# A change to a kernel

A Trainium2 kernel in Tile. Each change is traced through the code before it is run; then its result is given, and at the end why.

## The inputs

From the reference program:

~~~python
D_MODEL = 1024
BATCH = 1
SEQ = 128
DEPTH = 2
DEC_BATCH = 1
DEC_SEQ = 1024
PAST_LEN = 128
GRID_W = 64
N_EVEN = (DEPTH + 1) // 2
N_ODD = DEPTH // 2
CONV_CH = D_MODEL // 2
FOURIER_CH = D_MODEL - CONV_CH
FOURIER_GROUPS = 4
FOURIER_GROUP_CH = FOURIER_CH // FOURIER_GROUPS
SSM_GROUP_CH = 16
SSM_GROUPS = D_MODEL // SSM_GROUP_CH
SSM_STATE = 64
D_FF = ((8 * D_MODEL + 3 * 256 - 1) // (3 * 256)) * 256
N_MOD = 6
RMS_EPS = 1e-6
LAMBDA_RE_MAX = -1e-4
kernel_name = 'bidir_conv_fourier_s5_prefix_dit'
_drawn_inputs = setup_inputs
def setup_inputs(seed: int = 0) -> dict:
    key = jax.random.key(seed)
    ks = jax.random.split(key, 24)
    f32 = jnp.float32
    def nrm(k, shape, s):
        return s * jax.random.normal(k, shape, f32)
    G, P, Hg = SSM_GROUPS, SSM_STATE, SSM_GROUP_CH
    lam_shape = (N_ODD, 2, G, P)
    return {
        'x_prompt': nrm(ks[0], (BATCH, SEQ, D_MODEL), 1.0),
        'x_sample': nrm(ks[1], (DEC_BATCH, DEC_SEQ, D_MODEL), 1.0),
        'state_ssm': nrm(ks[2], (DEC_BATCH, N_ODD, 2, G, P, 2), 0.5),
        'c': nrm(ks[3], (DEC_BATCH, D_MODEL), 1.0),
        'c_ctx': nrm(ks[4], (D_MODEL,), 1.0),
        'w_ada': nrm(ks[5], (DEPTH, D_MODEL, N_MOD * D_MODEL), 0.5 * D_MODEL ** -0.5),
        'b_ada': nrm(ks[6], (DEPTH, N_MOD * D_MODEL), 0.02),
        'norm1_g': 1.0 + nrm(ks[7], (DEPTH, D_MODEL), 0.02),
        'norm2_g': 1.0 + nrm(ks[8], (DEPTH, D_MODEL), 0.02),
        'final_g': 1.0 + nrm(ks[9], (D_MODEL,), 0.02),
        'w_in_mix': nrm(ks[10], (N_EVEN, D_MODEL, 3 * CONV_CH + FOURIER_CH), D_MODEL ** -0.5),
        'w_conv': nrm(ks[11], (N_EVEN, 3, CONV_CH), 3 ** -0.5),
        'w_out_mix': nrm(ks[12], (N_EVEN, CONV_CH + FOURIER_CH, D_MODEL), (CONV_CH + FOURIER_CH) ** -0.5),
        'ssm_lambda_re': -0.5 + nrm(ks[13], lam_shape, 0.01),
        'ssm_lambda_im': math.pi * jnp.arange(P, dtype=f32) + nrm(ks[14], lam_shape, 0.01),
        'ssm_log_step': jax.random.uniform(ks[15], (N_ODD, 2, G), f32, math.log(1e-3), math.log(1e-1)),
        'ssm_b_re': nrm(ks[16], (N_ODD, 2, G, P, Hg), (2 * Hg) ** -0.5),
        'ssm_b_im': nrm(ks[17], (N_ODD, 2, G, P, Hg), (2 * Hg) ** -0.5),
        'ssm_c_re': nrm(ks[18], (N_ODD, 2, G, Hg, P), (2 * P) ** -0.5),
        'ssm_c_im': nrm(ks[19], (N_ODD, 2, G, Hg, P), (2 * P) ** -0.5),
        'ssm_d': nrm(ks[20], (N_ODD, D_MODEL), 1.0),
        'w_glu': nrm(ks[21], (N_ODD, D_MODEL, 2 * D_MODEL), D_MODEL ** -0.5),
        'w_ffn_in': nrm(ks[22], (DEPTH, D_MODEL, 2 * D_FF), D_MODEL ** -0.5),
        'w_ffn_out': nrm(ks[23], (DEPTH, D_FF, D_MODEL), D_FF ** -0.5),
    }
def setup_inputs(seed=0):
    import zlib
    import numpy as np
    out = dict(_drawn_inputs(seed))
    spreads = {}
    factors = {'norm1_g': 2.916,
     'norm2_g': 7.542,
     'final_g': 8.098,
     'ssm_lambda_re': 20.704,
     'ssm_c_re': 21.6,
     'state_ssm': 8.0,
     'ssm_c_im': 8.0}
    for name, (base, spread) in spreads.items():
        noise = np.random.default_rng([zlib.crc32(name.encode()), seed]).standard_normal(out[name].shape)
        drawn = base * np.exp(spread * noise) if base else spread * noise
        out[name] = __import__('jax').numpy.asarray(drawn.astype(out[name].dtype))
    for name, factor in factors.items():
        out[name] = (out[name] * factor).astype(out[name].dtype)
    return out
~~~

## The kernel

This version passes the check below. Parts that the changes do not touch are left out, as marked.

~~~python
import math
from contextlib import ExitStack
import numpy as np
import concourse.bass as bass
import concourse.tile as tile
from concourse import mybir
from concourse.masks import make_identity
from concourse._compat import with_exitstack
F32 = mybir.dt.float32
F32R = mybir.dt.float32r
I32 = mybir.dt.int32
AF = mybir.ActivationFunctionType
OP = mybir.AluOpType
PSUM = bass.MemoryType.PSUM
DRAM = bass.MemoryType.DRAM
D = 1024
NF = D // 128
LAT = 1024
CTX = 128
TOK = LAT + CTX
CW = 384
NCH = TOK // CW
DFF = 2816
NH = DFF // 128
GRID = 64
EPS = 1e-6
T8 = 8
NC_LAT = LAT // T8
NC_CTX = CTX // T8
UW = NC_CTX + 1 + NC_LAT
W = UW + 1
LX = NC_CTX + 1
SLOT = 8 * W
def segs(ch):
    lo, hi = ch * CW, (ch + 1) * CW
    out = []
    if lo < LAT:
        out.append((lo, min(hi, LAT), 0))
    if hi > LAT:
        out.append((max(lo, LAT), hi, 1))
    return out
# ... lines 42 to 49 left out
):
    nc = tc.nc
    V, S, G, PE = nc.vector, nc.scalar, nc.gpsimd, nc.tensor
    uid = [0]
    def nm(p):
        uid[0] += 1
        return f"{p}{uid[0]}"
    const = ctx.enter_context(tc.tile_pool(name="const", bufs=1))
    dram = ctx.enter_context(tc.tile_pool(name="dram", bufs=1, space=DRAM))
    psp = ctx.enter_context(tc.tile_pool(name="psp", bufs=1, space=PSUM))
    wp = ctx.enter_context(tc.tile_pool(name="wp", bufs=2))
    xp = ctx.enter_context(tc.tile_pool(name="xp", bufs=8))
    rqp = ctx.enter_context(tc.tile_pool(name="rqp", bufs=16))
    def bank(p="mm"):
        return psp.tile([128, 512], F32, tag="mm", name=nm(p), bufs=6)
    def aux(p="ax"):
        return psp.tile([128, 512], F32, tag="ax", name=nm(p), bufs=2)
    def xtile(p="x"):
        return xp.tile([128, TOK], F32, tag="x", name=nm(p))
    ident = const.tile([128, 128], F32, name="ident")
    make_identity(nc, ident)
    ones = const.tile([128, 1], F32, name="ones")
    V.memset(ones, 1.0)
    vec_a = const.tile([128, 96], F32, name="vec_a")
    vec_b = const.tile([128, 64], F32, name="vec_b")
    modt = [const.tile([128, 48, 2], F32, name=f"modt{l}") for l in range(2)]
    scale_t = [const.tile([128, 4, 8, 2], F32, name=f"scalet{l}") for l in range(2)]
    cond = const.tile([128, 8, 32], F32, name="cond")
    sel = const.tile([128, 2], F32, name="sel")
    N1, N2, FG, WC = 0, 16, 32, 40
    NVB = 52
    def load_w(src, k0, nk, c0, ncol):
        raw = wp.tile([128, 1024], F32, tag="wraw", name=nm("wraw"))
        r3 = raw[:, :nk * ncol].rearrange("p (k c) -> p k c", k=nk)
        nc.sync.dma_start(r3, src[k0 * 128:(k0 + nk) * 128, c0:c0 + ncol].rearrange("(k p) c -> p k c", p=128))
        hi = wp.tile([128, 1024], F32R, tag="whi", name=nm("whi"))
        lo = wp.tile([128, 1024], F32R, tag="wlo", name=nm("wlo"))
        n = nk * ncol
        S.activation(hi[:, :n], raw[:, :n], AF.Copy)
        V.tensor_sub(lo[:, :n], raw[:, :n], hi[:, :n].bitcast(F32))
        return (hi[:, :n].rearrange("p (k c) -> p k c", k=nk), lo[:, :n].rearrange("p (k c) -> p k c", k=nk))
    def mm3(ps, w, wk, wc, xs, start, stop):
        wh = w[0][:, wk, wc:wc + 128]
        wl = w[1][:, wk, wc:wc + 128]
        PE.matmul(ps, wh, xs[0], start=start, stop=False)
        PE.matmul(ps, wh, xs[1], start=False, stop=False)
        PE.matmul(ps, wl, xs[0], start=False, stop=stop)
    def gemm_tile(w, wc, h, ch):
        ps = bank()
        for k in range(NF):
            mm3(ps[:, :CW], w, k, wc, h[k][ch], k == 0, k == NF - 1)
        return ps[:, :CW]
    class Pools:
        def __init__(self, hp, act, tmp, nt=4, na=24, ns=0):
            self.hp, self.act, self.tmp, self.nt, self.na, self.ns = hp, act, tmp, nt, na, ns
        def a(self, p, dt=F32):
            return self.act.tile([128, CW], dt, tag="a", name=nm(p), bufs=self.na)
        def h(self, p, dt=F32):
            return self.hp.tile([128, CW], dt, tag="h", name=nm(p), bufs=48)
        def s(self, p, dt=F32):
            return self.act.tile([128, CW], dt, tag="s", name=nm(p), bufs=self.ns) if self.ns else self.a(p, dt)
        def t(self, p):
            return self.tmp.tile([128, CW], F32, tag="tmp", name=nm(p), bufs=self.nt)
        def pair(self, p, src, lo_eng=None, alloc=None):
            alloc = alloc or self.h
            hi, lo = alloc(p + "h", F32R), alloc(p + "l", F32R)
            S.activation(hi, src, AF.Copy)
            (lo_eng or V).tensor_sub(lo, src, hi.bitcast(F32))
            return hi, lo
    def rsqrt(v, n):
        i1 = rqp.tile([128, 12], I32, tag="rq", name=nm("rq"))
        i2 = rqp.tile([128, 12], I32, tag="rq", name=nm("rq"))
        a = rqp.tile([128, 12], F32, tag="rq", name=nm("rq"))
        V.tensor_scalar(i1[:, :n], v.bitcast(I32), 1, None, op0=OP.arith_shift_right)
        V.tensor_scalar(i2[:, :n], i1[:, :n], -1.0, 1597463007.0, op0=OP.mult, op1=OP.add)
        y = i2[:, :n].bitcast(F32)
        for _ in range(3):
            V.tensor_mul(a[:, :n], y, y)
            V.scalar_tensor_tensor(a[:, :n], a[:, :n], -0.5, v, op0=OP.mult, op1=OP.mult)
            V.scalar_tensor_tensor(y, a[:, :n], 1.5, y, op0=OP.add, op1=OP.mult)
        return y
    class Norm:
        def __init__(self, alloc):
            self.alloc, self.r, self.sq, self.ssq = alloc, {}, {}, {}
        def add(self, xt, f, ch):
            lo, hi = ch * CW, (ch + 1) * CW
            if f == 0:
                self.ssq[ch] = self.alloc("ssq")
                S.activation(self.ssq[ch], xt[:, lo:hi], AF.Square)
                return
            sq = self.alloc("sq")
            S.activation(sq, xt[:, lo:hi], AF.Square)
            if f < NF - 1:
                G.tensor_add(self.ssq[ch], self.ssq[ch], sq)
            else:
                self.sq[ch] = sq
        def finish(self, ch):
            ps = aux("nst")
            ssq, sq = self.ssq.pop(ch), self.sq.pop(ch)
            for j in range(3):
                for part in (ssq, sq):
                    PE.matmul(ps[:, j:j + 1], part[:, j * 128:(j + 1) * 128], ones, start=part is not sq, stop=part is sq)
            v = rqp.tile([128, 12], F32, tag="rq", name=nm("v"))
            V.tensor_scalar(v[:, :3], ps[:, :3], 1.0 / D, EPS, op0=OP.mult, op1=OP.add)
            self.r[ch] = rsqrt(v[:, :3], 3)
        def scale(self, ch):
            return spread(self.r[ch])
    def spread(r):
        rb = aux("nrb")
        for j in range(3):
            PE.transpose(rb[:, j * 128:(j + 1) * 128], r[:, j:j + 1].to_broadcast([128, 128]), ident)
        return rb
    def modulated(P, rb, ch, xs, l, which, h):
        sc = scale_t[l]
        lo, hi = ch * CW, (ch + 1) * CW
        for f in range(NF):
            t = P.t("t")
            V.tensor_mul(t, xs[f][:, lo:hi], rb[:, :CW])
            for a, b, s in segs(ch):
                S.activation(t[:, a - lo:b - lo], t[:, a - lo:b - lo], AF.Identity,
                             scale=sc[:, which, f, s:s + 1], bias=modt[l][:, 24 * which + f, s:s + 1])
            h[f][ch] = P.pair("h", t, G if f % 2 else V)
    def newh():
        return [[None] * NCH for _ in range(NF)]
    def vectors(P):
        ra = P.t("ra")[:, :128]
        nc.scalar.dma_start(ra[:96], b_ada.rearrange("l (r p) -> (l r) p", p=128))
        pa = aux()
        PE.transpose(pa[:, :96], ra[:96], ident[:96, :96])
        V.tensor_copy(vec_a, pa[:, :96])
        rb = P.t("rb")[:, :128]
        nc.scalar.dma_start(rb[0:8], c.rearrange("o (r p) -> (o r) p", p=128))
        nc.scalar.dma_start(rb[8:16], c_ctx.rearrange("(r p) -> r p", p=128))
        nc.scalar.dma_start(rb[16:32], norm1_g.rearrange("l (r p) -> (l r) p", p=128))
        nc.scalar.dma_start(rb[32:48], norm2_g.rearrange("l (r p) -> (l r) p", p=128))
        nc.scalar.dma_start(rb[48:56], final_g.rearrange("(r p) -> r p", p=128))
        nc.scalar.dma_start(rb[56:68], w_conv.rearrange("o t (r p) -> (o t r) p", p=128))
        pb = aux()
        PE.transpose(pb[:, :68], rb[:68], ident[:68, :68])
        V.tensor_copy(vec_b[:, :NVB], pb[:, 16:68])
        V.memset(cond, 0.0)
        S.activation(cond[:, :, 0:2], pb[:, :16].rearrange("p (s k) -> p k s", s=2), AF.Silu)
        V.memset(sel, 0.0)
        for j in range(4):
            V.tensor_copy(sel[32 * j:32 * j + 2, :], ident[32 * j:32 * j + 2, 32 * j:32 * j + 2])
    def ada_slice(P, l, s, eng=None):
        ps = aux("ada")
        for k in range(8):
            raw = P.s("araw")
            (eng or nc.sync).dma_start(raw, w_ada[l, k * 128:(k + 1) * 128, s * CW:(s + 1) * CW])
            j = k % 4
            PE.matmul(ps[32 * j:32 * j + 32, :CW], cond[:, k, :], raw, start=(k < 4), stop=(k >= 4))
        row = P.t("arow")
        S.activation(row, ps[:, :CW], AF.Copy)
        yield
        po = aux("adat")
        for i in range(3):
            PE.matmul(po[:, 2 * i:2 * i + 2], row[:, 128 * i:128 * i + 128], sel, start=True, stop=True)
        V.tensor_add(modt[l][:, 3 * s:3 * s + 3, :], po[:, :6].rearrange("p (i s) -> p i s", s=2),
                     vec_a[:, 48 * l + 3 * s:48 * l + 3 * s + 3, None].to_broadcast([128, 3, 2]))
    def ada_load(pool, l, s):
        raw = pool.tile([128, 8, 128], F32, tag="araw", name=nm("araw"), bufs=1)
        nc.scalar.dma_start(raw, w_ada[l, :, s * 128:s * 128 + 128].rearrange("(k p) c -> p k c", p=128))
        return raw
    def ada_block(pool, l, s, raw):
        ps = aux("ada")
        for k in range(8):
            j = k % 4
            PE.matmul(ps[32 * j:32 * j + 32, :128], cond[:, k, :], raw[:, k, :], start=(k < 4), stop=(k >= 4))
        row = pool.tile([128, 128], F32, tag="arow", name=nm("arow"), bufs=2)
        S.activation(row, ps[:, :128], AF.Copy)
        yield
        po = aux("adat")
        PE.matmul(po[:, 0:2], row, sel, start=True, stop=True)
        V.tensor_scalar(modt[l][:, s, :], po[:, 0:2], vec_a[:, 48 * l + s:48 * l + s + 1], None, op0=OP.add)
    def ada_scale(l, which):
        V.tensor_scalar(scale_t[l][:, which], modt[l][:, 24 * which + 8:24 * which + 16, :], 1.0, None, op0=OP.add)
        g0 = (N1 if which == 0 else N2) + 8 * l
        V.tensor_mul(scale_t[l][:, which], scale_t[l][:, which],
                     vec_b[:, g0:g0 + 8, None].to_broadcast([128, 8, 2]))
    def gate(l, which, f, s):
        return modt[l][:, 24 * which + 16 + f, s:s + 1]
    sgn_col = const.tile([128, 1], F32, name="sgn_col")
    nc.scalar.dma_start(sgn_col, dft_edge)
    def mixer(P, big, x, h, norm2, hn):
        def bslot(p):
            return big.tile([128, TOK], F32, tag="b", name=nm(p))
        small = P.tmp.tile([128, 256], F32, tag="dsm", name="dsm", bufs=1)
        nc.scalar.dma_start(small, dft_small)
        z = []
        zps = P.tmp.tile([128, 512], F32, tag="zps", name="zps", bufs=1)
        zed = P.tmp.tile([128, 4, 2], F32, tag="zed", name="zed", bufs=1)
        s_l = 1.0 / math.sqrt(LAT * 128)
        def four_in(i):
            w = load_w(w_in_mix[0], 0, NF, 1536 + i * 128, 128)
            ft = bslot("f")
            for ch in range(NCH):
                S.activation(ft[:, ch * CW:(ch + 1) * CW], gemm_tile(w, 0, h, ch), AF.Copy)
            fo = bslot("ff")
            V.tensor_add(fo[:, 1:512], ft[:, 1:512], ft[:, 1023:512:-1])
            V.tensor_copy(fo[:, 0:513:512], ft[:, 0:513:512])
            V.memset(fo[:, 513:514], 0.0)
            V.tensor_sub(fo[:, 514:1025], ft[:, 1:512], ft[:, 1023:512:-1])
            return ft, fo
        def channel_dft(i, ft, fo):
            zt = [P.a("z") for _ in range(3)]
            for g in range(3):
                ps = aux("cd")
                for j in range(3):
                    q = 3 * g + j
                    src = ft[:, LAT:TOK] if q == 8 else fo[:, q * 128 + (q >= 4):q * 128 + 128 + (q >= 4)]
                    PE.matmul(ps[:, j * 128:(j + 1) * 128], src, small[:, 128:256] if 4 <= q < 8 else small[:, 0:128],
                              start=True, stop=True)
                S.activation(zt[g], ps[:, :CW], AF.Copy)
            ps = aux("cd")
            PE.matmul(ps[:, :128], ft[:, LAT:TOK], small[:, 128:256], start=True, stop=True)
            PE.matmul(ps[:, 128:129], small[:, :128], fo[:, 512:513], start=True, stop=True)
            S.activation(zps[:, i * 128:(i + 1) * 128], ps[:, :128], AF.Copy, scale=-1.0)
            S.activation(zed[:, i, 0:1], ps[:, 128:129], AF.Copy, scale=s_l)
            S.activation(zed[:, i, 1:2], ps[:, 128:129], AF.Copy, scale=-s_l)
            z.append([zt[q // 3][:, (q % 3) * 128:(q % 3 + 1) * 128] for q in range(9)])
        def conv_part(i, between):
            wg = load_w(w_in_mix[0], 0, NF, i * 128, 128)
            wv = load_w(w_in_mix[0], 0, NF, 1024 + i * 128, 128)
            qs = []
            for ch in range(NCH):
                gs = P.t("gs")
                S.activation(gs, gemm_tile(wg, 0, h, ch), AF.Copy)
                V.tensor_mul(gs, gs, gemm_tile(wv, 0, h, ch))
                q = P.a("q")
                S.activation(q, gs, AF.Copy, scale=vec_b[:, WC + 4 + i:WC + 5 + i])
                for a, b, s in segs(ch):
                    wd = CTX if s else GRID
                    qv = q[:, a - ch * CW:b - ch * CW].rearrange("p (r w) -> p r w", w=wd)
                    pv = gs[:, a - ch * CW:b - ch * CW].rearrange("p (r w) -> p r w", w=wd)
                    V.scalar_tensor_tensor(qv[:, :, 1:], pv[:, :, :wd - 1], vec_b[:, WC + i:WC + i + 1],
                                           qv[:, :, 1:], op0=OP.mult, op1=OP.add)
                    V.scalar_tensor_tensor(qv[:, :, :wd - 1], pv[:, :, 1:], vec_b[:, WC + 8 + i:WC + 9 + i],
                                           qv[:, :, :wd - 1], op0=OP.mult, op1=OP.add)
                qs.append(q)
            between()
            wo = load_w(w_in_mix[0], 0, NF, 512 + i * 128, 128)
            for ch in range(NCH):
                V.tensor_mul(qs[ch], qs[ch], gemm_tile(wo, 0, h, ch))
            between()
            return qs
        ada = []
        def ada_next():
            if ada:
                next(ada.pop(), None)
            if ns[0] < 16:
                ada.append(ada_slice(P, 0, ns[0], nc.scalar))
                next(ada[0])
                ns[0] += 1
        ns = [6]
# ... lines 305 to 313 left out
        for i in range(1, 4):
            cv.append(conv_part(i, ada_next))
        ada_next()
        ada_scale(0, 1)
        dc = [bslot("dc") for _ in range(4)]
        for half in range(2):
            for m, src in enumerate((dft_cos, dft_sin)):
                nc.scalar.dma_start(dc[2 * m + half][:, :1024].rearrange("p (k c) -> p k c", k=2),
                                    src[half * 256:(half + 1) * 256].rearrange("(k p) c -> p k c", p=128))
        y = newh()
        for i in range(4):
            pc, pn, pp = bank("pc"), bank("pn"), aux("pp")
            for j in range(4):
                PE.matmul(pc, z[i][j], dc[j // 2][:, (j % 2) * 512:(j % 2) * 512 + 512], start=(j == 0), stop=(j == 3))
# ... lines 328 to 335 left out
            for e in range(2):
                S.activation(yf[:, e:512:2], pc[:, e::2], AF.Identity, scale=s_l, bias=zed[:, i, e:e + 1])
            S.activation(yf[:, 512:513], pp[:, 128:129], AF.Identity, scale=s_l, bias=zed[:, i, 0:1])
            V.scalar_tensor_tensor(yf[:, 1023:512:-1], pn[:, 1:], s_l, yf[:, 1:512], op0=OP.mult, op1=OP.add)
            V.scalar_tensor_tensor(yf[:, 0:512], pn, -s_l, yf[:, 0:512], op0=OP.mult, op1=OP.add)
            S.activation(yf[:, LAT:TOK], pp[:, :128], AF.Copy, scale=1.0 / 128)
            for ch in range(NCH):
                y[i][ch] = P.pair("y", cv[i][ch])
            for ch in range(NCH):
                y[4 + i][ch] = P.pair("y", yf[:, ch * CW:(ch + 1) * CW])
        for ch in range(NCH):
            for o in range(NF):
                w = load_w(w_out_mix[0], 0, NF, o * 128, 128)
                update(x, o, ch, gemm_tile(w, 0, y, ch), 0, 0)
                norm2.add(x[o], o, ch)
                if ch and o == 0:
                    norm2.finish(ch - 1)
                if ch and o == 1:
                    modulated(P, norm2.scale(ch - 1), ch - 1, x, 0, 1, hn)
        norm2.finish(NCH - 1)
        modulated(P, norm2.scale(NCH - 1), NCH - 1, x, 0, 1, hn)
    def update(x, o, ch, ps, l, which):
        for a, b, s in segs(ch):
            V.scalar_tensor_tensor(x[o][:, a:b], ps[:, a - ch * CW:b - ch * CW], gate(l, which, o, s),
                                   x[o][:, a:b], op0=OP.mult, op1=OP.add)
    def ffn(P, l, x, h, norm_next, steps=None, nsteps=0, at_end=None, per_chunk=None):
        hid = {}
        done = [0.0, 0.0]
        def pump(work):
            done[0] += work
            while steps is not None and done[1] < nsteps * min(1.0, done[0] / (NH * NCH * 2 * 24 + NH * NF * NCH * 3)):
                done[1] += 1
                next(steps, None)
        def inner(j):
            wg = load_w(w_ffn_in[l], 0, NF, j * 128, 128)
            wu = load_w(w_ffn_in[l], 0, NF, DFF + j * 128, 128)
            hid[j] = []
            for ch in range(NCH):
                sg = P.t("sg")
                S.activation(sg, gemm_tile(wg, 0, h, ch), AF.Silu)
                pump(24)
                V.tensor_mul(sg, sg, gemm_tile(wu, 0, h, ch))
                hid[j].append(P.pair("hid", sg, alloc=P.a))
                pump(24)
# ... lines 380 to 408 left out
    rho = const.tile([128, 64], F32, name="rho")
    e_d = dram.tile([8, 2, 128, 1024], F32, name="e_d")
    f_d = dram.tile([8, 2, 128, 1024], F32, name="f_d")
    t_d = dram.tile([8, 2, 128, 8 * W], F32, name="t_d")
    m_d = dram.tile([8, 16, T8, 8, 128], F32, name="m_d")
    u_d = dram.tile([8, 128, T8, UW], F32, name="u_d")
    yd_d = dram.tile([8, 128, T8, UW], F32, name="yd_d")
    x_d = dram.tile([8, 128, TOK], F32, name="x_d")
    def exp_poly(P, x, n):
        def t(p, dt=F32):
            return P.s(p, dt)[:, :n]
# ... lines 420 to 422 left out
        V.tensor_scalar(k, xc, 1.4426950408889634, 12582912.0, op0=OP.mult, op1=OP.add)
# ... lines 424 to 428 left out
        V.tensor_scalar(p, r, cs[7], None, op0=OP.mult)
# ... lines 430 to 433 left out
        V.tensor_scalar(k, k, 127.0, 8388608.0, op0=OP.add, op1=OP.mult)
        V.tensor_copy(ki, k)
        V.scalar_tensor_tensor(p, p, 1.0, ki.bitcast(F32), op0=OP.add, op1=OP.mult)
        return p
    def sincos(P, a, n):
        def t(p):
            return P.s(p)[:, :n]
# ... lines 441 to 460 left out
        V.tensor_scalar(sn, z, c_s[8], None, op0=OP.mult)
# ... lines 462 to 465 left out
        V.scalar_tensor_tensor(sn, sn, 1.0, r, op0=OP.add, op1=OP.mult)
        V.tensor_scalar(cn, z, c_c[9], None, op0=OP.mult)
# ... lines 468 to 471 left out
        V.tensor_scalar(cn, cn, 1.0, None, op0=OP.add)
        return sn, cn
    def state_layout(dst0, dst1, dup):
        ps = aux("sl")
        PE.transpose(ps[:, :128], dup, ident)
        V.tensor_copy(dst0, ps[0:64, 0:64])
        V.tensor_copy(dst1, ps[64:128, 64:128])
    class Tables:
        def __init__(self, pool):
            def t(n, k):
                return pool.tile([128, k, 64], F32, name=n, bufs=1)
            self.pf = [t("pf0", 10), t("pf1", 10)]
            self.pe = [t("pe0", 8), t("pe1", 8)]
            self.t2 = [t("t20", 8), t("t21", 8)]
            self.w = [t("w0", 1), t("w1", 1)]
        def build(self, P, pool):
            def sm(p, k=1):
                return pool.tile([128, k, 64], F32, tag=p, name=nm(p), bufs=1)
            lam = []
            for i, src in enumerate((ssm_lambda_re, ssm_lambda_im)):
                dup = pool.tile([128, 128], F32, tag="dup", name=nm("dup"), bufs=2)
# ... lines 493 to 562 left out
            yield
    def cmul(dst, a, b, c, d, tmp, op):
        V.tensor_mul(dst, a, b)
        V.tensor_mul(tmp, c, d)
        V.tensor_tensor(dst, dst, tmp, op=op)
    def table_steps(P, pool, tb):
        dcol = pool.tile([64, 32], F32, name="dcol", bufs=1)
        idb = pool.tile([64, 16], F32, name="idb", bufs=1)
# ... lines 571 to 574 left out
        def wt(p):
            return pool.tile([128, CW], F32, tag="wt", name=nm(p), bufs=4)
        def fetch(f):
            raw, nat = [], []
            for i in range(2):
                br = pool.tile([128, 8, 16], F32, tag=f"br{i}", name=nm("br"), bufs=1)
# ... lines 581 to 590 left out
        def prepare(f, raw, nat):
# ... lines 592 to 595 left out
            for i in range(2):
                ctt = pool.tile([128, 8, 16], F32, tag=f"ct{i}", name=nm("ct"), bufs=1)
                S.activation(ctt.rearrange("p g c -> p (g c)"), ps[:, 128 * i:128 * i + 128], AF.Copy)
                ct.append(ctt)
                bb.append(pool.tile([128, 8, 16], F32, tag=f"bb{i}", name=nm("bb"), bufs=1))
# ... lines 601 to 605 left out
        def batch(f, q, ct, bb):
            g0, l0 = 8 * f + 2 * q, 2 * q
            B = [bb[i][:, l0:l0 + 2, :, None].to_broadcast([128, 2, 16, 8]) for i in range(2)]
            C = [ct[i][:, l0:l0 + 2, None, :].to_broadcast([128, 2, 10, 16]) for i in range(2)]
# ... lines 610 to 643 left out
            def level(k):
                n = min(2 ** k, W - 2 ** k)
                o = 2 ** k
                cb = [t2[i][:, :, k:k + 1].to_broadcast([128, 2, n]) for i in range(2)]
                tmp = P.s("tm")[:, :2 * n].rearrange("p (g c) -> p g c", g=2)
                cmul(tt[0][:, :, o:o + n], tt[0][:, :, 0:n], cb[0], tt[1][:, :, 0:n], cb[1], tmp, OP.subtract)
                cmul(tt[1][:, :, o:o + n], tt[1][:, :, 0:n], cb[0], tt[0][:, :, 0:n], cb[1], tmp, OP.add)
# ... lines 651 to 691 left out
        raw, ns, ada = ada_load(pool, 1, 0), 0, []
# ... lines 693 to 709 left out
    class S5In:
        def __init__(self, pool, x, norm):
            self.pool, self.x, self.norm = pool, x, norm
            self.us = [pool.tile([128, SLOT], F32, tag=tag, name=nm("u"), bufs=S5.BUFS[tag])[:, :T8 * UW]
                       .rearrange("p (t c) -> p t c", t=T8) for tag in ("D", "D", "D", "D", "re", "re", "re", "tp")]
            for f in range(NF):
                self.last = G.memset(self.us[f][:, :, NC_CTX:LX], 0.0)
        def chunk(self, ch, then=None):
            lo, hi = ch * CW, (ch + 1) * CW
            rb = self.norm.scale(ch)
            for f in range(NF):
                t = self.pool.tile([128, CW], F32, tag="t", name=nm("t"), bufs=4)
# ... lines 722 to 731 left out
    class S5:
        def __init__(self, pool, x):
            self.pools, self.x = [pool], x
            self.st, self.e, self.tab, self.u, self.m, self.d0, self.zp = {}, {}, {}, {}, {}, {}, {}
            self.smask = pool.tile([128, W], F32, name="smask", bufs=1)
            G.memset(self.smask, 1.0)
            G.memset(self.smask[:, 0:1], 0.0)
            G.memset(self.smask[0:64, LX:LX + 1], 0.0)
            G.memset(self.smask[64:128, NC_LAT + 1:NC_LAT + 2], 0.0)
            for f in range(2):
                self.load_t(f)
            self.decay(0)
        def begin(self, P, pool):
            self.P = P
            self.pools.append(pool)
            self.fin = [P.tmp.tile([128, 64], F32, name=f"fin{i}", bufs=1) for i in range(2)]
            self.fz = [[P.tmp.tile([128, 1024], F32, name=f"fz{d}{i}", bufs=1) for i in range(2)] for d in range(2)]
            self.load_e(0)
        def states(self):
            P = self.P
            self.h0 = [P.tmp.tile([128, 2, 64], F32, name=f"h0{i}", bufs=1) for i in range(2)]
# ... lines 753 to 766 left out
        BUFS = {"U": 3, "T": 4, "d0": 2, "D": 4, "re": 3, "tp": 1, "yz": 4}
        def t(self, tag, p):
            return self.pools[tag in ("U", "yz")].tile([128, SLOT], F32, tag=tag, name=nm(p),
                                                                         bufs=self.BUFS[tag])
        @staticmethod
        def g3(t, w=W):
            return t[:, :8 * w].rearrange("p (g c) -> p g c", g=8)
        def load_e(self, f):
            e = []
            for i in range(2):
                et = wp.tile([128, 1024], F32, tag=("wraw", "whi")[i], name=nm("E"))
                nc.sync.dma_start(et, e_d[f, i])
                e.append(et)
            self.e[f] = e
        def load_t(self, f):
            tt = []
            for i in range(2):
                ttt = self.t("T", "T")
                nc.sync.dma_start(ttt, t_d[f, i])
                tt.append(ttt)
            self.tab[f] = tt
        def load_in(self, f):
            u = self.t("U", "U")
            nc.sync.dma_start(self.g3(u, UW), bass.AP(tensor=u_d.tensor, offset=u_d[f].offset,
                                                      ap=[[UW, 128], [16 * T8 * UW, 8], [1, UW]]))
            self.u[f] = self.g3(u, UW)
        def load_out(self, f):
            m = wp.tile([128, 1024], F32, tag="wlo", name=nm("M"))
            nc.sync.dma_start(m, m_d[f].rearrange("c t g n -> (c t) (g n)"))
            for d in range(2):
                for i in range(2):
                    nc.sync.dma_start(self.fz[d][i][64 * d:64 * d + 64], f_d[f, i, 64 * d:64 * d + 64])
            self.m[f] = m
        def decay(self, f):
            d0 = self.t("d0", "d0")
            for g in range(8):
                S.activation(self.g3(d0)[:, g, :], self.smask, AF.Copy, scale=rho[:, 8 * f + g:8 * f + g + 1])
            self.d0[f] = d0
# ... lines 805 to 822 left out
        def rot(self, tt, a, b, op_re, op_im):
            re, tmp = self.t("re", "re"), self.t("tp", "tp")
            V.tensor_mul(re, tt[0], a)
            V.tensor_mul(tmp, tt[1], b)
            V.tensor_tensor(re, re, tmp, op=op_re)
            V.tensor_mul(b, tt[0], b)
            V.tensor_mul(a, tt[1], a)
            V.tensor_tensor(b, b, a, op=op_im)
            return re, b
        def scan(self, f):
            tt, ds = self.st[f]
            d0 = self.d0.pop(f)
            r = self.rot(tt, ds[0], ds[1], OP.add, OP.subtract)
            for i in range(2):
                V.tensor_tensor_scan(r[i], d0, r[i], 0.0, op0=OP.mult, op1=OP.add)
            z = self.rot(tt, r[0], r[1], OP.subtract, OP.add)
            self.st[f] = z
        def back(self, f):
            z, u3, m = self.st.pop(f), self.u.pop(f), self.m.pop(f)
            yt = self.t("yz", "y")
            for b0, nb in ((0, 3), (3, 3), (6, 2)):
                ps = bank("Y")
                for j in range(nb):
                    g = b0 + j
# ... lines 847 to 862 left out
        def gelu(self, f):
            zt = xtile("z")
            zv = self.g3(self.zp.pop(f), UW)
            S.activation(zt[:, :LAT].rearrange("p (t c) -> p t c", t=T8), zv[:, :, LX:], AF.Gelu_apprx_tanh)
            S.activation(zt[:, LAT:].rearrange("p (t c) -> p t c", t=T8), zv[:, :, :NC_CTX], AF.Gelu_apprx_tanh)
            return zt
        def spill(self, f):
            xs = self.t("yz", "xs")
            for a, b in ((0, LAT), (LAT, TOK)):
                G.tensor_scalar(xs[:, a:b].rearrange("p (t c) -> p t c", t=T8),
                                self.x[f][:, a:b].rearrange("p (c t) -> p t c", t=T8), 1.0, 0.0, op0=OP.mult, op1=OP.add)
            nc.gpsimd.dma_start(x_d[f], xs[:, :TOK])
        def run(self, after):
            z = []
            self.front(0)
            for f in range(NF):
# ... lines 879 to 890 left out
                if f > 1:
                    z.append(self.gelu(f - 2))
                with tc.issue_after(after.ins if hasattr(after, "ins") else after):
                    self.spill(f)
            self.back(NF - 1)
            z += [self.gelu(f) for f in (NF - 2, NF - 1)]
            return z
    def states_out(P, fin):
        st = P.t("st")[0:64, :256].rearrange("g (d p r) -> g d p r", d=2, r=2)
        for i in range(2):
            ps = aux("fin")
            PE.transpose(ps[:64, :128], fin[i], ident)
            V.tensor_copy(st[:, :, :, i], ps[:64, :128].rearrange("g (d p) -> g d p", d=2))
        nc.sync.dma_start(new_state[0, 0].rearrange("d g p r -> g d (p r)"),
                          st.rearrange("g d p r -> g d (p r)"))
    def glu(P, z, x, norm, hn):
        for ch in range(NCH):
            for i in range(NF):
                wg = load_w(w_glu[0], 0, NF, D + i * 128, 128)
                wa = load_w(w_glu[0], 0, NF, i * 128, 128)
                sg = P.t("sg")
                S.activation(sg, gemm_tile(wg, 0, z, ch), AF.Sigmoid)
                pa = gemm_tile(wa, 0, z, ch)
                lo = ch * CW
                for a, b, s in segs(ch):
                    V.scalar_tensor_tensor(sg[:, a - lo:b - lo], pa[:, a - lo:b - lo], gate(1, 0, i, s),
                                           sg[:, a - lo:b - lo], op0=OP.mult, op1=OP.mult)
                V.tensor_add(x[i][:, lo:lo + CW], x[i][:, lo:lo + CW], sg)
                norm.add(x[i], i, ch)
                if ch and i == 0:
                    norm.finish(ch - 1)
                    modulated(P, norm.scale(ch - 1), ch - 1, x, 1, 1, hn)
        norm.finish(NCH - 1)
        modulated(P, norm.scale(NCH - 1), NCH - 1, x, 1, 1, hn)
    def final_out(P, op, norm, x, ch):
        r = norm.r[ch]
        lo = ch * CW
        for half in range(2):
            pss = [bank("fo") for _ in range(3)]
            for q in range(4):
                f = 4 * half + q
                t = P.t("t")
                V.tensor_scalar(t, x[f][:, lo:lo + CW], vec_b[:, FG + f:FG + f + 1], None, op0=OP.mult)
                for j in range(3):
                    PE.transpose(pss[j][:, q * 128:(q + 1) * 128], t[:, j * 128:(j + 1) * 128], ident)
            for j in range(3):
                o = op.tile([128, 512], F32, tag="o", name=nm("o"))
                if j == 1:
                    V.tensor_scalar(o, pss[j], r[:, j:j + 1], None, op0=OP.mult)
                else:
                    S.activation(o, pss[j], AF.Copy, scale=r[:, j:j + 1])
                b = 3 * ch + j
                cs = slice(half * 512, half * 512 + 512)
                if b < 8:
                    nc.sync.dma_start(y_sample[0].rearrange("(c t) d -> t c d", t=T8)[b, :, cs], o)
                else:
                    for t in range(T8):
                        nc.sync.dma_start(y_prompt[0].rearrange("(c t) d -> t c d", t=T8)[t, :, cs],
                                          o[16 * t:16 * t + 16, :])
    x = [xtile() for _ in range(NF)]
    with ExitStack() as right:
        hp = right.enter_context(tc.tile_pool(name="hp", bufs=1, side="right", reuse_waits="tile"))
        with tc.tile_pool(name="act0", bufs=1, reuse_waits="tile") as act, \
                tc.tile_pool(name="tmp0", bufs=2, reuse_waits="tile") as tmp0, tc.tile_pool(name="big0", bufs=5, reuse_waits="tile") as big0:
            P = Pools(hp, act, tmp0, 3)
            vectors(P)
            raws = []
            v9 = rqp.tile([128, 12], F32, tag="rq", name="v9")
            for i in range(9):
                r = [P.a("xr") for _ in range(3)]
                src = x_sample[0, i * 128:(i + 1) * 128, :] if i < 8 else x_prompt[0]
                for q in range(3):
                    n = min(CW, D - q * CW)
                    nc.sync.dma_start(r[q][:, :n], src[:, q * CW:q * CW + n])
                raws.append(r)
            ada = []
            for s in range(6):
                ada.append(ada_slice(P, 0, s))
                next(ada[-1])
                if s:
                    next(ada.pop(0), None)
            for i in range(9):
                sq = big0.tile([128, TOK], F32, tag="b", name=nm("sq"))
                for q in range(3):
                    n = min(CW, D - q * CW)
                    S.activation(sq[:, q * CW:q * CW + n], raws[i][q][:, :n], AF.Square)
                V.tensor_reduce(v9[:, i:i + 1], sq[:, :D], axis=mybir.AxisListType.X, op=OP.add)
            V.tensor_scalar(v9[:, :9], v9[:, :9], 1.0 / D, EPS, op0=OP.mult, op1=OP.add)
            r9 = rsqrt(v9[:, :9], 9)
            for ch in range(NCH):
                for f in range(NF):
                    ps = bank()
                    for j in range(3):
                        PE.transpose(ps[:, j * 128:(j + 1) * 128],
                                     raws[3 * ch + j][f // 3][:, (f % 3) * 128:(f % 3 + 1) * 128], ident)
                    if f % 2:
                        V.tensor_copy(x[f][:, ch * CW:(ch + 1) * CW], ps[:, :CW])
                    else:
                        S.activation(x[f][:, ch * CW:(ch + 1) * CW], ps[:, :CW], AF.Copy)
            next(ada.pop(0), None)
            ada_scale(0, 0)
            h = newh()
            for ch in range(NCH):
                modulated(P, spread(r9[:, 3 * ch:3 * ch + 3]), ch, x, 0, 0, h)
            n2 = Norm(P.a)
            hn = newh()
            mixer(P, big0, x, h, n2, hn)
            h = hn
            if stop_after == "mixer":
                for f in range(NF):
                    nc.sync.dma_start(dbg[f], x[f])
                return
        with tc.tile_pool(name="act1", bufs=1, reuse_waits="tile") as act, \
                tc.tile_pool(name="tmp1", bufs=2, reuse_waits="tile") as tmp1, tc.tile_pool(name="tab", bufs=1, reuse_waits="tile") as tab:
            P = Pools(hp, act, tmp1, 3, 18, 7)
            n3 = Norm(None)
            tb = Tables(tab)
            def fill():
                with tc.tile_pool(name="tb0", bufs=5, reuse_waits="tile") as tb0:
                    yield from tb.build(P, tb0)
                with tc.tile_pool(name="wk", bufs=1, reuse_waits="tile") as wk:
                    g = table_steps(P, wk, tb)
                    yield from g
                    ada_scale(1, 0)
                    ada_scale(1, 1)
                    yield
            s5 = {}
            def at_end():
                right.pop_all().close()
                np3 = left.enter_context(tc.tile_pool(name="np3", bufs=1, reuse_waits="tile"))
                n3.alloc = lambda p: np3.tile([128, CW], F32, tag=p, name=nm(p), bufs=3)
                s5["big"] = right.enter_context(tc.tile_pool(name="big1", bufs=1, side="right", reuse_waits="tile"))
                s5["run"] = S5(s5["big"], x)
                s5["in"] = S5In(s5["big"], x, n3)
            def per_chunk(ch):
                s5["in"].chunk(ch)
            with ExitStack() as left:
                ffn(P, 0, x, h, n3, fill(), 415, at_end, per_chunk)
            if stop_after == "ffn0":
                for f in range(NF):
                    nc.sync.dma_start(dbg[f], x[f])
                return
        with tc.tile_pool(name="big2", bufs=1, reuse_waits="tile") as big2, \
                tc.tile_pool(name="tmp2", bufs=2, reuse_waits="tile") as tmp2:
            P = Pools(None, None, tmp2)
            s5, s5_in = s5["run"], s5["in"]
            s5.begin(P, big2)
            s5_in.chunk(NCH - 1, s5.load_in)
            s5.states()
            z = s5.run(s5_in.last)
            states_out(P, s5.fin)
    with tc.tile_pool(name="hp1", bufs=1, side="right", reuse_waits="tile") as hp, \
            tc.tile_pool(name="act2", bufs=1, reuse_waits="tile") as act, tc.tile_pool(name="tmp3", bufs=2, reuse_waits="tile") as tmp3, \
            tc.tile_pool(name="outp", bufs=6, reuse_waits="tile") as outp:
        P = Pools(hp, act, tmp3)
        zz = newh()
        for f in range(NF):
            zz[f][0] = P.pair("z", z[f][:, :CW])
        x = [xtile() for _ in range(NF)]
        for f in range(NF):
            for ch in (1, 2):
                zz[f][ch] = P.pair("z", z[f][:, ch * CW:(ch + 1) * CW])
            nc.gpsimd.dma_start(x[f], x_d[f])
        n4 = Norm(P.a)
        h = newh()
        glu(P, zz, x, n4, h)
        if stop_after == "glu":
            for f in range(NF):
                nc.sync.dma_start(dbg[f], x[f])
            return
        n5 = Norm(P.a)
        ffn(P, 1, x, h, n5, per_chunk=lambda ch: final_out(P, outp, n5, x, ch))
        final_out(P, outp, n5, x, NCH - 1)
def dft_constants():
    n = np.arange(128)
    ang = 2.0 * np.pi * ((n[:, None] * n[None, :]) % 128) / 128.0
    small = np.concatenate([np.cos(ang), np.sin(ang)], axis=1).astype(np.float32)
    m = np.arange(512)
    ang = 2.0 * np.pi * ((m[:, None] * m[None, :]) % LAT) / float(LAT)
# ... lines 1070 to 1076 left out
_INS = ['x_prompt', 'x_sample', 'state_ssm', 'c', 'c_ctx', 'w_ada', 'b_ada', 'norm1_g', 'norm2_g', 'final_g',
        'w_in_mix', 'w_conv', 'w_out_mix', 'ssm_lambda_re', 'ssm_lambda_im', 'ssm_log_step',
        'ssm_b_re', 'ssm_b_im', 'ssm_c_re', 'ssm_c_im', 'ssm_d', 'w_glu', 'w_ffn_in', 'w_ffn_out']
_OUTS = [('y_prompt', (1, 128, 1024)), ('y_sample', (1, 1024, 1024)), ('new_state', (1, 1, 2, 64, 64, 2))]
def kernel(**inputs):
    import concourse.bacc as _bacc
    from concourse.bass_utils import run_bass_kernel_spmd as _run
    nc = _bacc.Bacc("TRN2", target_bir_lowering=False, num_devices=1)
    arrays, args = {}, {}
    data = [(n, np.ascontiguousarray(inputs[n])) for n in _INS] + list(dft_constants().items())
    for name, a in data:
        arrays[f"in_{name}_dram"] = a
        args[name] = nc.dram_tensor(f"in_{name}_dram", a.shape, mybir.dt.from_np(a.dtype), kind="ExternalInput").ap()
    for name, shape in _OUTS:
        args[name] = nc.dram_tensor(f"out_{name}_dram", shape, F32, kind="ExternalOutput").ap()
    with tile.TileContext(nc) as tc:
        kernel_body(tc, **args)
    r = _run(nc, [arrays], core_ids=[0])
    return tuple(r.results[0][f"out_{name}_dram"] for name, _ in _OUTS)
~~~

## The check

Each version is built for the chip and then run in the instruction-level simulator with its race detector on. The run must end, and the outputs must be finite and agree with the reference within bounds. A version can fail by a data race, a semaphore race, a deadlock, NaN or inf, wrong values, a read of memory that it has not written, or a refusal by the build. The simulator fills memory that was never written with NaN and refuses most reads of bytes that still belong to an earlier tile. Tile gives a tile its slot at its first write; tiles of one tag take their slots in the order in which the code first writes them, while other ready work may be reordered; a deadlock over slots is found when the kernel is built.

## Change 1, to the kernel above

~~~diff
--- before.py
+++ after.py
@@ -211,12 +211,12 @@
         raw = pool.tile([128, 8, 128], F32, tag="araw", name=nm("araw"), bufs=1)
         nc.scalar.dma_start(raw, w_ada[l, :, s * 128:s * 128 + 128].rearrange("(k p) c -> p k c", p=128))
         return raw
-    def ada_block(pool, l, s, raw):
+    def ada_block(pool, l, s, raw, nrow=2):
         ps = aux("ada")
         for k in range(8):
             j = k % 4
             PE.matmul(ps[32 * j:32 * j + 32, :128], cond[:, k, :], raw[:, k, :], start=(k < 4), stop=(k >= 4))
-        row = pool.tile([128, 128], F32, tag="arow", name=nm("arow"), bufs=2)
+        row = pool.tile([128, 128], F32, tag="arow", name=nm("arow"), bufs=nrow)
         S.activation(row, ps[:, :128], AF.Copy)
         yield
         po = aux("adat")
@@ -231,7 +231,69 @@
         return modt[l][:, 24 * which + 16 + f, s:s + 1]
     sgn_col = const.tile([128, 1], F32, name="sgn_col")
     nc.scalar.dma_start(sgn_col, dft_edge)
-    def mixer(P, big, x, h, norm2, hn):
+    def start(P, st, x, h):
+        raws = []
+        for i in range(9):
+            r = st.tile([128, D], F32, tag="xr", name=nm("xr"), bufs=6)
+            nc.sync.dma_start(r, x_sample[0, i * 128:(i + 1) * 128, :] if i < 8 else x_prompt[0])
+            raws.append(r)
+        vectors(P)
+        w = [load_w(w_in_mix[0], 0, NF, 1536 + i * 128, 128) for i in range(2)]
+        v9 = rqp.tile([128, 12], F32, tag="rq", name="v9")
+        for i in range(9):
+            for f0 in (0, 4):
+                ps = bank("xt")
+                for f in range(4):
+                    PE.transpose(ps[:, f * 128:(f + 1) * 128], raws[i][:, (f0 + f) * 128:(f0 + f + 1) * 128], ident)
+                for f in range(4):
+                    dst = x[f0 + f][:, i * 128:(i + 1) * 128]
+                    if f % 2:
+                        V.tensor_copy(dst, ps[:, f * 128:(f + 1) * 128])
+                    else:
+                        S.activation(dst, ps[:, f * 128:(f + 1) * 128], AF.Copy)
+            sq = st.tile([128, D], F32, tag="sq", name=nm("sq"), bufs=2)
+            S.activation(sq, raws[i], AF.Square)
+            V.tensor_reduce(v9[:, i:i + 1], sq, axis=mybir.AxisListType.X, op=OP.add)
+        V.tensor_scalar(v9[:, :9], v9[:, :9], 1.0 / D, EPS, op0=OP.mult, op1=OP.add)
+        r9 = rsqrt(v9[:, :9], 9)
+        rb = st.tile([128, TOK], F32, name="rb")
+        for ch in range(NCH):
+            S.activation(rb[:, ch * CW:(ch + 1) * CW], spread(r9[:, 3 * ch:3 * ch + 3])[:, :CW], AF.Copy)
+        banks = [bank("f") for _ in range(6)]
+        ada = []
+        def block(s):
+            raw = st.tile([128, 8, 128], F32, tag="araw", name=nm("araw"), bufs=4)
+            nc.sync.dma_start(raw, w_ada[0, :, s * 128:s * 128 + 128].rearrange("(k p) c -> p k c", p=128))
+            ada.append(ada_block(st, 0, s, raw, 4))
+            next(ada[-1])
+        def feature(f):
+            for _ in range(2):
+                next(ada.pop(0), None)
+            V.tensor_scalar(scale_t[0][:, 0, f, :], modt[0][:, 8 + f, :], 1.0, vec_b[:, N1 + f:N1 + f + 1],
+                            op0=OP.add, op1=OP.mult)
+            for ch in range(NCH):
+                lo, hi = ch * CW, (ch + 1) * CW
+                t = P.t("t")
+                V.tensor_mul(t, x[f][:, lo:hi], rb[:, lo:hi])
+                for a, b, s in segs(ch):
+                    S.activation(t[:, a - lo:b - lo], t[:, a - lo:b - lo], AF.Identity,
+                                 scale=scale_t[0][:, 0, f, s:s + 1], bias=modt[0][:, f, s:s + 1])
+                h[f][ch] = P.pair("h", t)
+            for i in range(2):
+                for ch in range(NCH):
+                    mm3(banks[3 * i + ch][:, :CW], w[i], f, 0, h[f][ch], f == 0, f == NF - 1)
+        for f in range(NF):
+            block(f)
+            block(8 + f)
+            if f:
+                feature(f - 1)
+        block(16)
+        block(17)
+        feature(NF - 1)
+        for _ in range(2):
+            next(ada.pop(0), None)
+        return banks
+    def mixer(P, big, x, h, norm2, hn, first):
         def bslot(p):
             return big.tile([128, TOK], F32, tag="b", name=nm(p))
         small = P.tmp.tile([128, 256], F32, tag="dsm", name="dsm", bufs=1)
@@ -241,10 +303,11 @@
         zed = P.tmp.tile([128, 4, 2], F32, tag="zed", name="zed", bufs=1)
         s_l = 1.0 / math.sqrt(LAT * 128)
         def four_in(i):
-            w = load_w(w_in_mix[0], 0, NF, 1536 + i * 128, 128)
+            w = load_w(w_in_mix[0], 0, NF, 1536 + i * 128, 128) if i > 1 else None
             ft = bslot("f")
             for ch in range(NCH):
-                S.activation(ft[:, ch * CW:(ch + 1) * CW], gemm_tile(w, 0, h, ch), AF.Copy)
+                S.activation(ft[:, ch * CW:(ch + 1) * CW], first[3 * i + ch][:, :CW] if i < 2 else gemm_tile(w, 0, h, ch),
+                             AF.Copy)
             fo = bslot("ff")
             V.tensor_add(fo[:, 1:512], ft[:, 1:512], ft[:, 1023:512:-1])
             V.tensor_copy(fo[:, 0:513:512], ft[:, 0:513:512])
@@ -950,51 +1013,16 @@
     x = [xtile() for _ in range(NF)]
     with ExitStack() as right:
         hp = right.enter_context(tc.tile_pool(name="hp", bufs=1, side="right", reuse_waits="tile"))
+        h = newh()
+        with tc.tile_pool(name="st", bufs=1, reuse_waits="tile") as st:
+            first = start(Pools(hp, None, st), st, x, h)
         with tc.tile_pool(name="act0", bufs=1, reuse_waits="tile") as act, \
-                tc.tile_pool(name="tmp0", bufs=2, reuse_waits="tile") as tmp0, tc.tile_pool(name="big0", bufs=5, reuse_waits="tile") as big0:
+                tc.tile_pool(name="tmp0", bufs=2, reuse_waits="tile") as tmp0, \
+                tc.tile_pool(name="big0", bufs=5, reuse_waits="tile") as big0:
             P = Pools(hp, act, tmp0, 3)
-            vectors(P)
-            raws = []
-            v9 = rqp.tile([128, 12], F32, tag="rq", name="v9")
-            for i in range(9):
-                r = [P.a("xr") for _ in range(3)]
-                src = x_sample[0, i * 128:(i + 1) * 128, :] if i < 8 else x_prompt[0]
-                for q in range(3):
-                    n = min(CW, D - q * CW)
-                    nc.sync.dma_start(r[q][:, :n], src[:, q * CW:q * CW + n])
-                raws.append(r)
-            ada = []
-            for s in range(6):
-                ada.append(ada_slice(P, 0, s))
-                next(ada[-1])
-                if s:
-                    next(ada.pop(0), None)
-            for i in range(9):
-                sq = big0.tile([128, TOK], F32, tag="b", name=nm("sq"))
-                for q in range(3):
-                    n = min(CW, D - q * CW)
-                    S.activation(sq[:, q * CW:q * CW + n], raws[i][q][:, :n], AF.Square)
-                V.tensor_reduce(v9[:, i:i + 1], sq[:, :D], axis=mybir.AxisListType.X, op=OP.add)
-            V.tensor_scalar(v9[:, :9], v9[:, :9], 1.0 / D, EPS, op0=OP.mult, op1=OP.add)
-            r9 = rsqrt(v9[:, :9], 9)
-            for ch in range(NCH):
-                for f in range(NF):
-                    ps = bank()
-                    for j in range(3):
-                        PE.transpose(ps[:, j * 128:(j + 1) * 128],
-                                     raws[3 * ch + j][f // 3][:, (f % 3) * 128:(f % 3 + 1) * 128], ident)
-                    if f % 2:
-                        V.tensor_copy(x[f][:, ch * CW:(ch + 1) * CW], ps[:, :CW])
-                    else:
-                        S.activation(x[f][:, ch * CW:(ch + 1) * CW], ps[:, :CW], AF.Copy)
-            next(ada.pop(0), None)
-            ada_scale(0, 0)
-            h = newh()
-            for ch in range(NCH):
-                modulated(P, spread(r9[:, 3 * ch:3 * ch + 3]), ch, x, 0, 0, h)
             n2 = Norm(P.a)
             hn = newh()
-            mixer(P, big0, x, h, n2, hn)
+            mixer(P, big0, x, h, n2, hn, first)
             h = hn
             if stop_after == "mixer":
                 for f in range(NF):
~~~

### Trace

1. The diff, in order.
- `ada_block` gains `nrow=2`, used as `bufs` of tag `arow`.
- New `start`: tags `xr` (6), `sq` (2), `rb` (1), `araw` (4), `arow` (4) and `tmp` (4) in pool `st`; 18 `xt` banks, then six banks `f` of tag `mm`; two `load_w` results; writes `x`, `h`, `modt[0]` blocks 0..17 and `scale_t[0][:, 0]`.
- `mixer` takes `first`; `four_in` for `i` 0 and 1 copies from `first[3 * i + ch]` instead of running a GEMM.
- The caller opens `st`, calls `start`, closes `st`, then opens `act0`, `tmp0`, `big0`; the old opening section goes.

2. `nrow`. Callers that pass four arguments still get `bufs=2`. In `st` every call passes 4, so the tag has one count. Nothing else changes.

3. Input tiles. Nine `xr` tiles share six slots, so `raws[6]` waits for `raws[0]`. Its readers are the eight transposes and the Square of trip `i=0`. Could this lock up, as the `load_w` DMAs and their `S.activation(hi...)` come in the code after the waiting DMA on sync and before the Square on ScalarE? The weight DMA needs only a `wraw` slot, and both slots exist. Tiles of one tag keep their order; other ready work may pass the waiting DMA. The transposes need `ident` and an `mm` bank, the Square needs an `sq` slot, and none of those waits for `raws[6]`. So `raws[0]` is released, then `raws[1]` and `raws[2]` for tiles 7 and 8. There is no cycle.

4. Transpose indices. For `i=0, f0=0`, columns 0..511 of `raws[0]` fill one bank as four 128-column blocks; block `f` goes to `x[f][:, 0:128]`. For `i=8, f0=4`, columns 512..1023 go to `x[4..7][:, 1024:1152]`. The removed code put feature `f` of block `3*ch+j` at `ch*384 + j*128`, which is the same `i*128`. Do ScalarE and VectorE collide when they read the even and odd blocks of one bank? The Trainium skill's PSUM page says that two such readers of one bank and quadrant collide. Tile serializes any same-bank pair of two engines within a tensor, and both read the one tile `ps`; that orders them.

5. Norm values. Column `i` of `v9` gets the sum over 1024 squares, for nine trips; all nine are written before the `tensor_scalar` over `:9`. `spread` fills 384 columns of an aux bank, and three copies fill `rb` from 0 to 1152. `rb` is complete before `feature` reads it. `vectors` also has a local `rb`, but it is a `tmp`-tagged tile with another name.

6. The generators. Trip `f=0` issues blocks 0 and 8. Trip 1 issues 1 and 9, so the list is 0, 8, 1, 9 with four `arow` tiles live; `feature(0)` pops 0 and 8. Trip 2 adds 2 and 10, taking the two released slots. Trip 7 adds 7 and 15, and `feature(6)` pops 6 and 14. Blocks 16 and 17 follow: the list is 7, 15, 16, 17. `feature(7)` pops 7 and 15; the closing loop pops 16 and 17. The four slots are never exceeded, and every generator finishes inside `st`. A block's first half ends with `ps` read into `row`, so no aux bank is held across the yield; two aux slots suffice.

7. Modulation columns. `block(s)` writes `modt[0][:, s, :]` using `vec_a` column `s`. The shift is column `f`, the scale column `8 + f`; both are written by the two pops at the head of `feature(f)`. The new formula is `(modt + 1) * vec_b[:, N1 + f]`, with `N1` 0. `ada_scale(0, 0)` computed that for the whole block. Scalar one is an immediate and scalar two a `[128,1]` pointer; VectorE takes either form, and with a single pointer there is no dtype conflict. Is a block missed between `start` and the mixer? `ns = [6]` begins at slice 6, and slices have three blocks, so it begins at block 18; 0..17 are covered.

8. PSUM in `ada_block`. Each of four quadrants gets `start` at `k<4` and accumulates at `k+4`. The zero region is per bank and quadrant, so the four groups stay apart. All 128 partitions by 128 columns are written before `row` reads them.

9. The six long groups. `banks[3*i+ch]` receives three matmuls per feature, with `start` only on the first at `f == 0` and `stop` only at `f == 7`: 24 matmuls. Could interleaving six open groups clear one another's bits? Each is its own tile, hence its own bank, and first_mm clears only its own bank. Weight index `f` matches `h[f][ch]` as `k` did in `gemm_tile`; weight columns `1536 + i * 128` are those of `four_in`.

10. All six `mm` slots then stay held until the copies. Does anything in `start` ask for a seventh? After the six are first written, only `aux` is used there: `ada_block` and nothing else. The earlier 18 `xt` tiles are all drained without needing these groups. In the mixer, `four_in(0)` and `four_in(1)` need no new bank and release three each. The calls of `four_in` and of `conv_part(0)` are in lines left out, so their order cannot be read.

11. Weights. `w[0]` and `w[1]` hold both `whi` and both `wlo` slots through `feature(7)`. No further `load_w` occurs in `start`; the mixer's next one waits for the last matmuls, which depend on nothing later.

12. Space and lifetime. `st` takes 24576 + 8192 + 4608 + 16384 + 2048 + 6144 = 61952 bytes. What follows at that place takes 36864 + 23040 + about 7.7 KiB, roughly 67600 bytes, and fitted before. `st` is therefore not the peak. `x`, `h` and the PSUM banks live in pools opened outside `st`; `w` in `wp`. No later line reads a tile of `st`. The `h` pairs number 8 × 3 × 2 = 48, exactly the 48 slots of tag `h`.

13. Removed work. The old `P.a` input tiles, `sq` in `big0` and six ada slices all have replacements above. `vectors(P)` still precedes the first reads of `cond`, `sel`, `vec_a` and `vec_b`; `P` there has `act=None`, but `vectors` and `feature` use only `t` and `pair` with `h`. `hn` and `n2` are still created in the caller.

14. Weighing. The riskiest new access is the read of `first[3 * i + ch]` in `four_in`, six banks carried across a pool boundary. It is closed by `first[3 * i + ch][:, :CW] if i < 2`, which needs no further bank, and by `f == NF - 1` ending each group beforehand. The remaining doubt is the unseen call order in the mixer. The forecast is a pass.

Verdict before the run: it passes the check (chance of passing: 86 in 100).

### Result

The version passed the check.

## Why change 1 passed

A near version read memory that it had not written, or went out of bounds:

~~~text
RuntimeError: Attempt to read data for sbuf tensor modt0_81 (id: 10) accessed memory that's uninitialized
~~~

From that version to this one:

~~~diff
--- before.py
+++ after.py
@@ -288,5 +288,9 @@
             if f:
                 feature(f - 1)
+        block(16)
+        block(17)
         feature(NF - 1)
+        for _ in range(2):
+            next(ada.pop(0), None)
         return banks
     def mixer(P, big, x, h, norm2, hn, first):
~~~

Change 1 replaces six `ada_slice` calls, `for s in range(6)`, each writing three columns of `modt[0]` through `modt[l][:, 3 * s:3 * s + 3, :]`. They covered columns 0 to 17. The mixer still resumes with `ns = [6]`, that is at column 18.

The new loop of `block(f)` and `block(8 + f)` covers only 0 to 15, all that `feature` needs for shift and scale. Columns 16 and 17 are the first two gate columns: `gate` returns `modt[l][:, 24 * which + 16 + f, s:s + 1]`, and `update(x, o, ch, ..., 0, 0)` reads it for `o` 0 and 1.

`block(16)` and `block(17)` supply them. Since `ada_block` writes `modt` only after its `yield`, the closing `for _ in range(2)` with `next(ada.pop(0), None)` is needed as well: `feature(NF - 1)` pops 7 and 15, leaving 16 and 17.

The near version lacks exactly these lines and stops on an uninitialized read of `modt0_81`. The message names the tensor but not the reader; likely it is `update` at `o` 0. The deciding rule is the check's: a read of memory not written is refused. The column ranges come from the code.

The trace in hindsight. The forecast was right. Step 7 decided it: slice 6 starts at block 18, and blocks 0 to 17 must come from `start`. Step 6 supplied the other half, that "the closing loop pops 16 and 17", so the deferred writes are issued. The trace did not name the gate columns' reader.

No step's conclusion is false. One figure in step 12 is off: the printed tiles of `tmp0` take 4608 + 1024 + 2048 + 32 = 7712 bytes, about 7.5 KiB and not 7.7; its total of roughly 67600 bytes stands.

Step 10 rested on the left-out call order of `four_in` and `conv_part(0)`. The pass settles that the six held `mm` banks cause no deadlock in the build or simulator run; step 3's doubt about the six `xr` slots is settled likewise. Nothing was run on a chip.

To carry over. When a change replaces a producer loop by one of another granularity, compare the full range the old loop wrote with the new range and with the index where the next producer resumes. If the new producer is a generator, also check that each one is resumed past its `yield`.
